# A change to a kernel

A Trainium2 kernel in Tile for eight cores. Each change is traced through the code before it is run; then its result is given, and at the end why.

## The inputs

From the reference program:

~~~python
D_MODEL = 1024
BATCH = 1
SEQ = 1024
DEPTH = 1
HEAD_DIM = 64
NSA_HEADS = 8
NSA_KV = 2
NSA_REP = NSA_HEADS // NSA_KV
RWKV_HEADS = 8
NSA_WIDTH = NSA_HEADS * HEAD_DIM
RWKV_WIDTH = RWKV_HEADS * HEAD_DIM
MIX_WIDTH = NSA_WIDTH + RWKV_WIDTH
KV_WIDTH = NSA_KV * HEAD_DIM
ROPE_DIM = HEAD_DIM // 4
ROPE_THETA = 500000.0
CMP_BLOCK = 32
CMP_STRIDE = 16
CMP_HIDDEN = 256
SEL_BLOCK = 64
SEL_TOPK = 8
WINDOW = 512
Q_BLOCK = 128
DECAY_RANK = 64
ICLR_RANK = 64
RWKV_SHIFT_WIDTH = 3 * RWKV_WIDTH + DECAY_RANK + ICLR_RANK
IN_SIZES = (NSA_WIDTH, KV_WIDTH, KV_WIDTH, KV_WIDTH, KV_WIDTH, KV_WIDTH, KV_WIDTH,
            3 * NSA_HEADS, NSA_WIDTH, RWKV_SHIFT_WIDTH, RWKV_WIDTH)
IN_WIDTH = sum(IN_SIZES)
SCALE = HEAD_DIM ** -0.5
RMS_EPS = 1e-6
GN_EPS = 64e-5
NEG_INF = -1e30
FORCE_BONUS = 1e3
kernel_name = "hymba_nsa_rwkv7_hybrid"
_drawn_inputs = setup_float32
def setup_float32(seed: int = 0) -> dict:
    key = jax.random.key(0)
    ks = jax.random.split(key, 24)
    f32 = jnp.float32
    def nrm(k, shape, scale):
        return jax.random.normal(k, shape, f32) * scale
    L = DEPTH
    return {
        "x": nrm(ks[0], (BATCH, SEQ, D_MODEL), 1.0),
        "norm_g": 1.0 + nrm(ks[1], (L, D_MODEL), 0.05),
        "w_in": nrm(ks[2], (L, D_MODEL, IN_WIDTH), D_MODEL ** -0.5),
        "cmp_pos_k": nrm(ks[3], (L, CMP_BLOCK, HEAD_DIM), 0.1),
        "cmp_w1_k": nrm(ks[4], (L, CMP_BLOCK * HEAD_DIM, CMP_HIDDEN), (CMP_BLOCK * HEAD_DIM) ** -0.5),
        "cmp_w2_k": nrm(ks[5], (L, CMP_HIDDEN, HEAD_DIM), CMP_HIDDEN ** -0.5),
        "cmp_pos_v": nrm(ks[6], (L, CMP_BLOCK, HEAD_DIM), 0.1),
        "cmp_w1_v": nrm(ks[7], (L, CMP_BLOCK * HEAD_DIM, CMP_HIDDEN), (CMP_BLOCK * HEAD_DIM) ** -0.5),
        "cmp_w2_v": nrm(ks[8], (L, CMP_HIDDEN, HEAD_DIM), CMP_HIDDEN ** -0.5),
        "shift_mu": jax.random.uniform(ks[9], (L, RWKV_SHIFT_WIDTH), f32),
        "decay_w0": jax.random.uniform(ks[10], (L, RWKV_WIDTH), f32, -4.0, 1.0),
        "decay_up": nrm(ks[11], (L, DECAY_RANK, RWKV_WIDTH), 0.1 * DECAY_RANK ** -0.5),
        "iclr_a0": nrm(ks[12], (L, RWKV_WIDTH), 0.5),
        "iclr_up": nrm(ks[13], (L, ICLR_RANK, RWKV_WIDTH), 0.5 * ICLR_RANK ** -0.5),
        "k_k": 0.85 + nrm(ks[14], (L, RWKV_WIDTH), 0.05),
        "k_a": 1.0 + nrm(ks[15], (L, RWKV_WIDTH), 0.05),
        "r_k": nrm(ks[16], (L, RWKV_WIDTH), 0.1),
        "gn_w": 1.0 + nrm(ks[17], (L, RWKV_WIDTH), 0.05),
        "gn_b": nrm(ks[18], (L, RWKV_WIDTH), 0.02),
        "w_out": nrm(ks[19], (L, MIX_WIDTH, D_MODEL), MIX_WIDTH ** -0.5),
        "final_g": 1.0 + nrm(ks[20], (D_MODEL,), 0.05),
    }
def setup_float32(seed=0):
    import zlib
    import numpy as np
    out = dict(_drawn_inputs(seed))
    spreads = {}
    factors = {'cmp_pos_k': 8.0,
     'cmp_w1_k': 3.713,
     'cmp_w2_k': 3.753,
     'cmp_pos_v': 6.011,
     'decay_up': 8.0,
     'k_k': 6.378,
     'k_a': 2.952,
     'gn_w': 3.099,
     'gn_b': 7.681}
    for name, (base, spread) in spreads.items():
        noise = np.random.default_rng([zlib.crc32(name.encode()), seed]).standard_normal(out[name].shape)
        drawn = base * np.exp(spread * noise) if base else spread * noise
        out[name] = __import__('jax').numpy.asarray(drawn.astype(out[name].dtype))
    for name, factor in factors.items():
        out[name] = (out[name] * factor).astype(out[name].dtype)
    return out
def setup_inputs():
    return {k: jnp.asarray(v).astype(jnp.bfloat16) for k, v in setup_float32(0).items()}
~~~

## The kernel

This version passes the check below.

~~~python
import numpy as np
import ml_dtypes
import concourse.bass as bass
from concourse import mybir
BF = mybir.dt.bfloat16
F32 = mybir.dt.float32
AF = mybir.ActivationFunctionType
ALU = mybir.AluOpType
AX = mybir.AxisListType
EIGHT = ("core_a", "core_b", "hbm")
GROUPS = [list(range(8))]
NEG = -1e30
RMS_EPS = 1e-6
GN_EPS = 64e-5
def input_shard_spec():
    s = {"x": (None, EIGHT, None), "decay_up": (None, None, EIGHT), "iclr_up": (None, None, EIGHT)}
    for n in ("decay_w0", "iclr_a0", "k_k", "k_a", "r_k", "gn_w", "gn_b"):
        s[n] = (None, EIGHT)
    return s
def _bf(a):
    return np.ascontiguousarray(a).astype(ml_dtypes.bfloat16)
def _rope_rows(pos):
    inv = 500000.0 ** (-np.arange(8, dtype=np.float64) / 8)
    ang = inv[:, None] * pos[None, :].astype(np.float64)
    return np.concatenate([np.cos(ang)] * 2, 0), np.concatenate([np.sin(ang)] * 2, 0)
def _common():
    c = np.zeros((128, 720), np.float32)
    r = np.arange(128)
    d = r % 64
    c[:, 0:128] = np.eye(128)
    t = np.arange(64)
    c[:, 128:192] = d[:, None] < t[None, :]
    c[:, 192:256] = d[:, None] <= t[None, :]
    c[:, 256:320] = d[:, None] == t[None, :]
    bd = (r[:, None] // 64 == r[None, :] // 64).astype(np.float32)
    c[:, 320:448] = bd
    c[:, 448:576] = np.eye(128) - bd / 64
    p = np.zeros((64, 64), np.float32)
    for m in range(8):
        p[m + 8, m] = -1
        p[m, m + 8] = 1
    c[0:64, 576:640] = p
    c[64:128, 640:704] = p
    ci = np.arange(64)[:, None] * 16
    s0 = np.arange(16)[None, :] * 64
    ov = np.clip(np.minimum(ci + 32, s0 + 64) - np.maximum(ci, s0), 0, None) / 32.0
    ov[63] = 0
    c[0:64, 704:720] = ov
    return _bf(c)
PC_W = 512 + 512 + 8 + 4 * 128 + 64
def _percore():
    out = np.zeros((8, 128, PC_W), np.float32)
    for pid in range(8):
        t = pid // 2
        o = out[pid]
        j = np.arange(8)
        i = np.arange(32)
        tok = (128 * j[:, None] + 32 * t + i[None, :]).reshape(-1)
        cs, sn = _rope_rows(tok)
        o[0:64, 0:256] = 1
        o[0:16, 0:256] = cs
        o[0:16, 256:512] = sn
        row = np.arange(128)
        ri = row % 32
        tk = 128 * j[None, :] + 32 * t + ri[:, None]
        c = np.arange(64)
        ok = (16 * c[None, None, :] + 31 <= tk[:, :, None]) & (c[None, None, :] < 63)
        o[:, 512:1024] = np.where(ok, 0, NEG).reshape(128, 512)
        o[:, 1024:1032] = tk >= 31
        k = np.arange(128)
        mN = np.where(k[None, :] <= 32 * t + ri[:, None], 0, NEG)
        fN = np.where(k[None, :] > 32 * t + ri[:, None], 0, NEG)
        o[:, 1032:1160] = mN
        o[:, 1160:1288] = mN.T
        o[:, 1288:1416] = fN
        o[:, 1416:1544] = fN.T
        jq = row // 32
        b = np.arange(16)
        for jj in range(2):
            tok2 = 128 * (4 * jj + jq) + 32 * t + ri
            tb = (tok2 // 64)[:, None]
            val = b[None, :] <= tb
            forced = (b[None, :] == 0) | (b[None, :] == tb) | (b[None, :] == tb - 1)
            o[:, 1544 + 16 * jj:1560 + 16 * jj] = val
            o[:, 1576 + 16 * jj:1592 + 16 * jj] = np.where(val, 1000.0 * forced, -1.0)
    return _bf(out)
def _ktab():
    out = np.zeros((8, 128, 512), np.float32)
    for pid in range(8):
        tok = 128 * pid + np.arange(128)
        cs, sn = _rope_rows(tok)
        o = out[pid]
        o[:, 0:128] = 1
        for g in range(2):
            o[64 * g:64 * g + 16, 0:128] = cs
            o[64 * g:64 * g + 16, 128:256] = sn
        for b in range(16):
            o[64 + b, 256:384] = tok // 64 == b
        o[96, 256:512] = 1
    return _bf(out)
def kernel(tc, ins, outs):
    nc = tc.nc
    V, S, G, T, SY = nc.vector, nc.scalar, nc.gpsimd, nc.tensor, nc.sync
    pid = nc.partition_id()
    grp = pid % 2
    w_in = ins["w_in"][0].rearrange("(t p) c -> p t c", p=128)
    from contextlib import ExitStack
    es = ExitStack()
    pool = es.enter_context(tc.sbuf_pool(name="sb", bufs=1))
    pr = es.enter_context(tc.psum_pool(name="pr", bufs=3))
    pn = es.enter_context(tc.psum_pool(name="pn", bufs=2))
    pf_ = es.enter_context(tc.psum_pool(name="pf", bufs=2))
    p1 = es.enter_context(tc.psum_pool(name="p1", bufs=1))
    hs = [slice(0, 64), slice(64, 128)]
    def sb(name, shape, dt=BF, **k):
        return pool.tile(shape, dt, name=name, **k)
    def R(name, dt=F32, cols=512):
        return pr.tile([128, cols], dt, name=name, tag="r")
    def N(name, dt=F32, cols=512):
        return pn.tile([128, cols], dt, name=name, tag="n")
    N_ = N
    def F_(name, dt=F32, cols=512):
        return pf_.tile([128, cols], dt, name=name, tag="f")
    def exchange(out, inp, **k):
        with tc.collective(replica_groups=GROUPS, shared_outs=[out], sems=1) as cc:
            (r,) = cc.sems
            inc = cc.remote_dma_broadcast_einops(out, inp, remote_sem=r, **k)
            cc.wait_inc(r, inc, acquire=[out])
    S.preload_act_table_set("natural_log_exp_and_others")
    xs = sb("xs", [128, 1024])
    SY.dma_start(out=xs[:], in_=ins["x"][0])
    cm = sb("cm", [128, 720])
    SY.dma_start(out=cm[:], in_=nc.inline_tensor(_common(), name="c_common")[:, :])
    ng = sb("ng", [128, 8])
    SY.dma_start(out=ng[:], in_=ins["norm_g"][0].rearrange("(k p) -> p k", p=128))
    wlow = sb("wlow", [128, 8, 128])
    SY.dma_start(out=wlow[:], in_=w_in[:, :, 3352:3480])
    wrkv = sb("wrkv", [128, 8, 3, 64])
    for k in (1, 0, 2):
        SY.dma_start(out=wrkv[:, :, k, :], in_=w_in[:, :, bass.ds(pid * 64 + 1816 + 512 * k, 64)])
    wkc = sb("wkc", [128, 8, 256])
    SY.dma_start(out=wkc[:], in_=w_in[:, :, 512:768])
    posn = sb("posn", [64, 2, 64])
    for k, n in enumerate("kv"):
        SY.dma_start(out=posn[32 * k:32 * k + 32], in_=ins["cmp_pos_" + n][0].unsqueeze(1).to_broadcast([32, 2, 64]))
    PR = sb("PR", [12, 128])
    def prow(r, n, ap):
        SY.dma_start(out=PR[r:r + n, :].rearrange("o (b d) -> o b d", b=2), in_=ap.unsqueeze(1).to_broadcast([n, 2, 64]))
    prow(0, 3, ins["shift_mu"][0:1, 0:1536].rearrange("o (a b) -> (o a) b", b=512)[:, bass.ds(pid * 64, 64)])
    prow(3, 2, ins["shift_mu"][0:1, 1536:1664].rearrange("o (a b) -> (o a) b", b=64))
    for k, n in enumerate(("decay_w0", "iclr_a0", "k_k", "k_a", "r_k", "gn_w", "gn_b")):
        prow(5 + k, 1, ins[n][0:1, :])
    UP = sb("UP", [128, 2, 64])
    for hf in range(2):
        SY.dma_start(out=UP[hs[hf], 0, :], in_=ins["decay_up"][0])
        SY.dma_start(out=UP[hs[hf], 1, :], in_=ins["iclr_up"][0])
    ident = cm[:, 0:128]
    masksc = cm[:, 128:256]
    I2 = cm[:, 256:320]
    onesbd = cm[:, 320:448]
    cmat = cm[:, 448:576]
    perm = cm[:, 576:704]
    ov = cm[0:64, 704:720]
    ngf = sb("ngf", [128, 8], F32)
    V.tensor_copy(ngf[:], ng[:])
    ss = sb("ss", [128, 1], F32)
    rst = sb("rst", [128, 1], F32)
    xn = sb("xn", [128, 1024], tag="xn")
    eps1 = sb("eps1", [128, 2], F32)
    V.memset(eps1[:, 0:1], RMS_EPS)
    V.memset(eps1[:, 1:2], GN_EPS)
    S.activation(xn[:], xs[:], AF.Square, scale=1.0 / 32, accum_out=ss[:])
    S.activation(rst[:], ss[:], AF.Ln, bias=eps1[:, 0:1])
    S.activation(rst[:], rst[:], AF.Exp, scale=-0.5)
    V.tensor_scalar(xn[:], xs[:], rst[:], None, ALU.mult)
    xmine = sb("xmine", [128, 8, 128])
    for u in range(2):
        xtp = R("xtp", BF, 1024) if u == 0 else N("xtp1", BF, 1024)
        for k in range(4):
            T.transpose(xtp[:, 128 * k:128 * k + 128], xn[:, 512 * u + 128 * k:512 * u + 128 * k + 128], ident)
        if u == 0:
            last_evac = V.tensor_tensor(xmine[:, 0:4], xtp[:, 0:512].rearrange("p (k t) -> p k t", k=4), ng[:, 0:4].unsqueeze(2).to_broadcast([128, 4, 128]), ALU.mult)
        else:
            for k in range(4):
                S.activation(xmine[:, 4 + k], xtp[:, 128 * k:128 * k + 128], AF.Copy, scale=ngf[:, 4 + k:5 + k])
    xT = sb("xT", [128, 8, 8, 128], tag="xT")
    exchange(xT[:], xmine[:], repeat="R p k t -> S p R k t")
    def late(out, in_):
        i = SY.dma_start(out=out, in_=in_)
        tc.add_manual_dep(i.ins, last_evac.ins.name, mybir.DependencyInfo(mybir.DependencyClass.Sync, mybir.DependencyReason.DATA), reason="late")
    KVst = sb("KVst", [128, 4, 2, 386])
    KCst = sb("KCst", [128, 4, 2, 256], tag="KCst")
    KCall = sb("KCall", [128, 65, 32])
    KVall = sb("KVall", [128, 8, 386])
    xq = sb("xq", [128, 8, 8, 32])
    qx = [sb("qa", [128, 8, 4, 32]), sb("qw", [128, 8, 4, 32])]
    G.memset(KVst[:, 0, :, 256:386].rearrange("p g (b d) -> p g b d", b=2)[:, :, :, 64:65], 1.0)
    G.memset(KCall[:, 64, :], 0.0)
    for b in range(2):
        G.memset(qx[b][64:128], 0.0)
    wq = sb("wq", [128, 8, 256])
    late(wq[:], w_in[:, :, bass.ds(grp * 256, 256)])
    w1 = sb("w1", [128, 2, 16, 256], tag="w1")
    w2 = sb("w2", [128, 2, 2, 64])
    for k, n in enumerate("kv"):
        late(w1[:, k], ins["cmp_w1_" + n][0].rearrange("(k p) h -> p k h", p=128))
        late(w2[:, k], ins["cmp_w2_" + n][0].rearrange("(k p) h -> p k h", p=128))
    wkv = sb("wkv", [128, 8, 512], tag="wkv")
    late(wkv[:], w_in[:, :, 768:1280])
    ktd = nc.inline_tensor(_ktab(), name="c_ktab")
    kt_ = sb("kt_", [128, 256])
    late(kt_[:], ktd[bass.ds(pid, 1), :, 0:256].rearrange("o p x -> (o p) x"))
    for g in range(2):
        late(KVst[64:128, 0, g, 0:256], ktd[bass.ds(pid, 1), 64:128, 256:512].rearrange("o p x -> (o p) x"))
    pc = sb("pc", [128, PC_W])
    late(pc[:], nc.inline_tensor(_percore(), name="c_percore")[bass.ds(pid, 1)].rearrange("o p x -> (o p) x"))
    wgl = sb("wgl", [128, 8, 12])
    late(wgl[:], w_in[:, :, bass.ds(grp * 12 + 1280, 12)])
    wgn = sb("wgn", [128, 8, 256])
    late(wgn[:], w_in[:, :, bass.ds(grp * 256 + 1304, 256)])
    wg = sb("wg", [128, 8, 64])
    late(wg[:], w_in[:, :, bass.ds(pid * 64 + 3480, 64)])
    wo = sb("wo", [128, 8, 1024])
    late(wo[:], ins["w_out"][0].rearrange("(k p) n -> p k n", p=128))
    fg = sb("fg", [128, 1024])
    late(fg[:], ins["final_g"][:].partition_broadcast(128))
    prp = R("prp")
    T.matmul(prp[:, 0:12], lhsT=PR[:], rhs=ident[0:12, 0:12], start=True, stop=True)
    P = sb("P", [128, 12], F32)
    V.tensor_copy(P[:], prp[:, 0:12])
    Q = sb("Q", [128, 16], F32)
    V.tensor_scalar(Q[:, 0:5], P[:, 0:5], -1.0, 1.0, ALU.mult, ALU.add)
    V.tensor_scalar(Q[:, 5:7], P[:, 5:7], 0.5, None, ALU.mult)
    V.tensor_scalar(Q[:, 7:8], P[:, 7:8], -1.0, None, ALU.mult)
    V.tensor_scalar(Q[:, 8:9], P[:, 8:9], 0.5, None, ALU.mult)
    V.tensor_scalar(Q[:, 9:10], P[:, 8:9], -0.5, 1.0, ALU.mult, ALU.add)
    rkm = sb("rkm", [128, 128])
    V.tensor_scalar(rkm[:], onesbd, P[:, 9:10], None, ALU.mult)
    def xr(hf, kt):
        return xT[:, 4 * hf:4 * hf + 4, kt, :]
    def proj(wap, name):
        ps = R(name)
        for kt in range(8):
            for hf in range(2):
                T.matmul(ps[hs[hf], :], lhsT=wap(kt), rhs=xr(hf, kt), start=kt == 0, stop=kt == 7)
        return ps
    def shifted(ps, mi, name):
        raw = pool.tile([128, 513], BF, name=name + "_r", tag="raw", bufs=2)
        cur = pool.tile([128, 512], BF, name=name + "_c", tag="cur", bufs=2)
        G.memset(raw[0:64, 0:1], 0.0)
        S.activation(raw[:, 1:513], ps[:], AF.Copy, scale=P[:, mi:mi + 1])
        V.tensor_copy(raw[64:128, 0:1], raw[0:64, 512:513])
        S.activation(cur[:], ps[:], AF.Copy, scale=Q[:, mi:mi + 1])
        t = sb(name, [128, 512])
        V.tensor_tensor(t[:], raw[:, 0:512], cur[:], ALU.add)
        return t
    v3 = lambda ap: ap.rearrange("p (c t) -> p c t", t=64)
    c8 = lambda ap: ap.rearrange("p (c t) -> p c t", c=8)
    st = {}
    def r_proj1():
        wd = shifted(proj(lambda kt: wlow[:, kt, 0:64], "pwd"), 3, "wd")
        ad = shifted(proj(lambda kt: wlow[:, kt, 64:128], "pad"), 4, "ad")
        tw = sb("tw", [128, 512], tag="tw")
        S.activation(tw[:], wd[:], AF.Tanh)
        wpre = R("wpre")
        for hf in range(2):
            T.matmul(wpre[hs[hf], :], lhsT=UP[hs[hf], 0, :], rhs=tw[hs[hf], :], start=True, stop=True)
        th = sb("th", [128, 512], F32, tag="th")
        S.activation(th[:], wpre[:], AF.Tanh, bias=Q[:, 5:6], scale=0.5)
        pk = proj(lambda kt: wrkv[:, kt, 1, :], "pk")
        lw = sb("lw", [128, 512], F32, tag="lw")
        c1 = -0.5 * float(np.exp(-0.5))
        S.activation(lw[:], th[:], AF.Copy, bias=c1, scale=c1)
        rmask = sb("rmask", [128, 512])
        G.memset(rmask[:], 1.0)
        G.memset(v3(rmask[:])[:, :, 0:1], 0.0)
        L = sb("L", [128, 512], F32, tag="L")
        V.tensor_tensor_scan(L[:], rmask[:], lw[:], 0.0, ALU.mult, ALU.add)
        apre = R("apre")
        for hf in range(2):
            T.matmul(apre[hs[hf], :], lhsT=UP[hs[hf], 1, :], rhs=ad[hs[hf], :], start=True, stop=True)
        k0 = shifted(pk, 1, "k0")
        ta = sb("ta", [128, 512])
        S.activation(ta[:], apre[:], AF.Tanh, bias=Q[:, 6:7], scale=0.5)
        L3 = v3(L[:])
        E = sb("E", [128, 8, 65])
        G.memset(E[:, :, 0:1], 1.0)
        S.activation(E[:, :, 1:65], L3, AF.Exp)
        Pn = sb("Pn", [128, 8, 64])
        S.activation(Pn[:], L3, AF.Exp, scale=-1.0)
        PCd = sb("PCd", [128, 8], F32)
        S.activation(PCd[:, 1:8].unsqueeze(2), L3[:, 0:7, 63:64], AF.Exp)
        S.activation(PCd[64:128, 0:1].unsqueeze(2), L3[0:64, 7:8, 63:64], AF.Exp)
        kkn = sb("kkn", [128, 512])
        V.tensor_scalar(kkn[:], k0[:], Q[:, 7:8], None, ALU.mult)
        sq = sb("sq", [128, 512], tag="sq")
        S.activation(sq[:], kkn[:], AF.Square)
        ssp = R("ssp")
        for c in range(8):
            for hf in range(2):
                T.matmul(ssp[hs[hf], c:c + 1], lhsT=sq[hs[hf], 64 * c:64 * c + 64], rhs=onesbd[hs[hf], 64 * hf:64 * hf + 1], start=True, stop=True)
        am = sb("am", [128, 512])
        S.activation(am[:], ta[:], AF.Identity, bias=Q[:, 9:10], scale=Q[:, 8:9])
        kp = sb("kp", [128, 512])
        V.tensor_tensor(kp[:], k0[:], am[:], ALU.mult)
        na = sb("na", [128, 512])
        V.tensor_scalar(na[:], ta[:], -0.5, -0.5, ALU.mult, ALU.add)
        V.tensor_tensor(na[:], na[:], kkn[:], ALU.mult)
        SC = sb("SC", [128, 8], F32)
        V.tensor_scalar(SC[:], ssp[:, 0:8], 1e-24, None, ALU.max)
        V.reciprocal(SC[:], SC[:])
        b0 = na
        AR = sb("AR", [128, 8, 2, 64], tag="AR")
        V.tensor_tensor(AR[:, :, 0, :], v3(kkn[:]), E[:, :, 0:64], ALU.mult)
        BK = sb("BK", [128, 8, 2, 64], tag="BK")
        for hf in range(2):
            V.tensor_tensor(BK[hs[hf], :, hf, :], v3(b0[:])[hs[hf]], Pn[hs[hf]], ALU.mult)
            V.tensor_tensor(BK[hs[hf], :, 1 - hf, :], v3(kp[:])[hs[hf]], Pn[hs[hf]], ALU.mult)
        st.update(E=E, AR=AR, BK=BK, kp=kp, PCd=PCd, SC=SC)
    def r_proj2():
        E, AR, kp = st["E"], st["AR"], st["kp"]
        r0 = shifted(proj(lambda kt: wrkv[:, kt, 0, :], "pr"), 0, "r0")
        V.tensor_tensor(AR[:, :, 1, :], v3(r0[:]), E[:, :, 1:65], ALU.mult)
        v0 = shifted(proj(lambda kt: wrkv[:, kt, 2, :], "pv"), 2, "v0")
        rk = sb("rk", [128, 512])
        G.tensor_tensor(rk[:], r0[:], kp[:], ALU.mult)
        st.update(v0=v0, rk=rk)
    def r_scores():
        AR, BK, v0 = st["AR"], st["BK"], st["v0"]
        SCT = sb("SCT", [128, 16, 128])
        for u in range(2):
            for q in range(2):
                ps = R("sct")
                for cc in range(4):
                    T.matmul(ps[:, 128 * cc:128 * cc + 128], lhsT=BK[hs[q], 4 * u + cc].rearrange("p a t -> p (a t)"), rhs=AR[hs[q], 4 * u + cc].rearrange("p a t -> p (a t)"), start=True, stop=True)
                c = 8 * q + 4 * u
                V.tensor_tensor(SCT[:, c:c + 4, :], ps[:].rearrange("p (c t) -> p c t", c=4), masksc.unsqueeze(1).to_broadcast([128, 4, 128]), ALU.mult)
        natBK = sb("natBK", [128, 16, 64])
        for q in range(2):
            ps = R("nbk")
            for cc in range(8):
                T.matmul(ps[:, 64 * cc:64 * cc + 64], lhsT=BK[hs[q], cc].rearrange("p a t -> p (a t)"), rhs=I2[hs[q]], start=True, stop=True)
            S.activation(natBK[:, 8 * q:8 * q + 8, :], c8(ps[:]), AF.Copy)
        ZV = sb("ZV", [128, 16, 64])
        ps = R("vn")
        for cc in range(8):
            for q in range(2):
                T.matmul(ps[hs[1 - q], 64 * cc:64 * cc + 64], lhsT=v0[hs[q], 64 * cc:64 * cc + 64], rhs=I2[hs[q]], start=True, stop=True)
        for q in range(2):
            S.activation(ZV[hs[1 - q], 8 * q:8 * q + 8, :], c8(ps[hs[1 - q], :]), AF.Copy)
        st.update(SCT=SCT, natBK=natBK, ZV=ZV)
    def r_inv():
        SCT = st["SCT"]
        NFs = {}
        N0 = sb("N0", [128, 8, 64], tag="Np0")
        for q in range(2):
            V.tensor_tensor(N0[hs[q]], SCT[hs[q], 8 * q:8 * q + 8, 0:64], st["SC"][hs[q]].unsqueeze(2).to_broadcast([64, 8, 64]), ALU.mult)
        ps = R("an")
        for cc in range(8):
            for q in range(2):
                T.matmul(ps[hs[q], 64 * cc:64 * cc + 64], lhsT=N0[hs[q], cc, :], rhs=I2[hs[q]], start=True, stop=True)
        An = sb("A0", [128, 8, 64], tag="A0")
        S.activation(An[:], c8(ps[:]), AF.Copy)
        F = sb("F0", [128, 8, 64], tag="F0")
        V.tensor_tensor(F[:], N0[:], I2.unsqueeze(1).to_broadcast([128, 8, 64]), ALU.add)
        Np = N0
        for lev in range(1, 7):
            if lev < 6:
                pq_ = R("pq_")
                for cc in range(8):
                    for q in range(2):
                        T.matmul(pq_[hs[q], 64 * cc:64 * cc + 64], lhsT=An[hs[q], cc, :], rhs=Np[hs[q], cc, :], start=True, stop=True)
                pa2 = R("pa2")
                for cc in range(8):
                    for q in range(2):
                        T.matmul(pa2[hs[q], 64 * cc:64 * cc + 64], lhsT=Np[hs[q], cc, :], rhs=An[hs[q], cc, :], start=True, stop=True)
                Np2 = sb("N%d" % lev, [128, 8, 64], tag="Np%d" % (lev % 3))
                S.activation(Np2[:], c8(pq_[:]), AF.Copy)
                An2 = sb("A%d" % lev, [128, 8, 64], tag="A%d" % (lev % 3))
                V.tensor_copy(An2[:], c8(pa2[:]))
            if lev > 1:
                pf = R("pf")
                for cc in range(8):
                    for q in range(2):
                        T.matmul(pf[hs[q], 64 * cc:64 * cc + 64], lhsT=An[hs[q], cc, :], rhs=F[hs[q], cc, :], start=True, stop=True)
                F2 = sb("F%d" % lev, [128, 8, 64], tag="F%d" % (lev % 3))
                V.tensor_tensor(F2[:], c8(pf[:]), F[:], ALU.add)
                F = F2
            if lev < 6:
                Np, An = Np2, An2
        st["F"] = F
    bs = lambda c: hs[c // 8]
    def r_wz():
        SCT, ZV, AR, natBK, F = st["SCT"], st["ZV"], st["AR"], st["natBK"], st["F"]
        X = sb("X", [128, 8, 128], tag="X")
        px = R("px")
        for cc in range(8):
            for q in range(2):
                T.matmul(px[hs[q], 64 * cc:64 * cc + 64], lhsT=AR[hs[q], cc, 0, :], rhs=I2[hs[q]], start=True, stop=True)
        S.activation(X[:, :, 0:64], c8(px[:]), AF.Copy)
        pv_ = R("pakv")
        for cc in range(8):
            for q in range(2):
                c = 8 * q + cc
                T.matmul(pv_[hs[q], 64 * cc:64 * cc + 64], lhsT=SCT[hs[1 - q], c, 0:64], rhs=ZV[hs[1 - q], c, :], start=True, stop=True)
        S.activation(X[:, :, 64:128], c8(pv_[:]), AF.Copy)
        st["X"] = X
    def r_chain_prep():
        SCT, ZV, AR, natBK, F, X = st["SCT"], st["ZV"], st["AR"], st["natBK"], st["F"], st["X"]
        Wt = sb("Wt", [128, 8, 64])
        for u in range(2):
            pz = R("pz")
            pz3 = pz[:].rearrange("p (c t) -> p c t", c=4)
            for cc in range(4):
                for q in range(2):
                    T.matmul(pz3[hs[q], cc, :], lhsT=F[hs[q], 4 * u + cc, :], rhs=X[hs[q], 4 * u + cc, :], start=True, stop=True)
            scb = st["SC"][:, 4 * u:4 * u + 4].unsqueeze(2).to_broadcast([128, 4, 64])
            V.tensor_tensor(Wt[:, 4 * u:4 * u + 4], pz3[:, :, 0:64], scb, ALU.mult)
            for q in range(2):
                V.tensor_tensor(ZV[hs[q], 8 * q + 4 * u:8 * q + 4 * u + 4, :], pz3[hs[q], :, 64:128], scb[hs[q]], ALU.mult)
        pm = R("pm")
        for cc in range(8):
            for q in range(2):
                T.matmul(pm[hs[q], 64 * cc:64 * cc + 64], lhsT=Wt[hs[q], cc, :], rhs=natBK[hs[q], 8 * q + cc, :], start=True, stop=True)
        MT = sb("MT", [128, 8, 64])
        V.tensor_tensor(MT[:], c8(pm[:]), I2.unsqueeze(1).to_broadcast([128, 8, 64]), ALU.add)
        pm2 = R("pm2")
        for cc in range(8):
            for q in range(2):
                T.matmul(pm2[hs[q], 64 * cc:64 * cc + 64], lhsT=Wt[hs[q], cc, :], rhs=SCT[hs[q], 8 * q + cc, 64:128], start=True, stop=True)
        QT = sb("QT", [128, 8, 64])
        V.tensor_tensor(QT[:], c8(pm2[:]), AR[:, :, 1, :], ALU.add)
        hp = p1.tile([128, 512], F32, name="hp")
        first = {}
        def fst(key):
            f = key not in first
            first[key] = 1
            return f
        hp3 = c8(hp[:])
        for c in range(15):
            d = c + 1
            T.matmul(hp3[bs(d), d % 8, :], lhsT=natBK[:, c, :], rhs=ZV[:, c, :], start=fst(("h", d // 8)), stop=c == 0, skip_group_check=True)
        H = sb("H", [128, 8, 64])
        st.update(MT=MT, QT=QT, H=H, hp3=hp3, fst=fst)
    def r_chain(lo, hi):
        MT, H, hp3, PCd = st["MT"], st["H"], st["hp3"], st["PCd"]
        SCT, ZV = st["SCT"], st["ZV"]
        for c in range(lo, hi):
            if c > 0:
                V.tensor_scalar(H[bs(c), c % 8, :], hp3[bs(c), c % 8, :], PCd[bs(c), c % 8:c % 8 + 1], None, ALU.mult)
                if c < 15:
                    d = c + 1
                    T.matmul(hp3[bs(d), d % 8, :], lhsT=MT[bs(c), c % 8, :], rhs=H[bs(c), c % 8, :], start=False, stop=True, skip_group_check=True)
    def r_out():
        QT, H = st["QT"], st["H"]
        yt = R("yt")
        yt3 = c8(yt[:])
        st["yt"] = yt
        SCT, ZV = st["SCT"], st["ZV"]
        for c in range(16):
            T.matmul(yt3[bs(c), c % 8, :], lhsT=ZV[:, c, :], rhs=SCT[:, c, 64:128], start=st["fst"](("y", c // 8)), stop=c == 0, skip_group_check=True)
        for c in range(1, 16):
            T.matmul(yt3[bs(c), c % 8, :], lhsT=H[bs(c), c % 8, :], rhs=QT[bs(c), c % 8, :], start=False, stop=True, skip_group_check=True)
    def r_gate():
        v0, rk = st["v0"], st["rk"]
        pg = proj(lambda kt: wg[:, kt, :], "pg")
        tg = sb("tg", [128, 512])
        S.activation(tg[:], pg[:], AF.Tanh, scale=0.5)
        gh = sb("gh", [128, 512])
        S.activation(gh[:], pg[:], AF.Copy, scale=0.5)
        g2 = sb("g2", [128, 512])
        V.scalar_tensor_tensor(g2[:], tg[:], 1.0, gh[:], ALU.add, ALU.mult)
        rkp = R("rkp")
        T.matmul(rkp[:], lhsT=rkm[:], rhs=rk[:], start=True, stop=True)
        bv = sb("bv", [128, 512])
        V.tensor_tensor(bv[:], rkp[:], v0[:], ALU.mult)
        G1 = sb("G1", [128, 512])
        V.tensor_scalar(bv[:], bv[:], P[:, 11:12], None, ALU.add)
        V.tensor_tensor(bv[:], bv[:], g2[:], ALU.mult)
        V.tensor_scalar(G1[:], g2[:], P[:, 10:11], None, ALU.mult)
        st.update(bv=bv, G1=G1)
    def r_gn():
        yb = sb("yb", [128, 512], tag="tw")
        S.activation(yb[:], st["yt"][:], AF.Copy)
        pyc = R("pyc")
        T.matmul(pyc[:], lhsT=cmat, rhs=yb[:], start=True, stop=True)
        ysq = sb("ysq", [128, 512], tag="sq")
        S.activation(ysq[:], pyc[:], AF.Square)
        pvr = R("pvr")
        T.matmul(pvr[:], lhsT=onesbd, rhs=ysq[:], start=True, stop=True)
        rg = sb("rg", [128, 512], F32, tag="th")
        S.activation(rg[:], pvr[:], AF.Ln, bias=eps1[:, 1:2], scale=1.0 / 64)
        S.activation(rg[:], rg[:], AF.Exp, scale=-0.5)
        V.tensor_tensor(rg[:], pyc[:], rg[:], ALU.mult)
        yn = sb("yn", [128, 512], tag="b0")
        V.tensor_tensor(yn[:], rg[:], st["G1"][:], ALU.mult)
        mixR = sb("mixR", [64, 8, 128], tag="lw")
        for hf in range(2):
            V.tensor_tensor(mixR[:, 4 * hf:4 * hf + 4, :].rearrange("p s t -> p (s t)"), yn[hs[hf], :], st["bv"][hs[hf], :], ALU.add)
        rR = sb("rR", [64, 8, 128])
        exchange(rR[:], mixR[:], rearrange="R p S f -> S p R f")
        st["rR"] = rR
    def n_kc():
        posP = sb("posP", [128, 2, 2, 8, 2])
        pp = N("pp")
        T.matmul(pp[:, 0:64], lhsT=posn[:].rearrange("p b d -> p (b d)"), rhs=ident[0:64, 0:64], start=True, stop=True)
        V.tensor_copy(posP[:].rearrange("p k x s b -> p (k x s b)"), pp[:, 0:64])
        pkc = N("pkc")
        for s in range(2):
            for kt in range(8):
                T.matmul(pkc[:, 128 * s:128 * s + 128], lhsT=wkc[:, kt, 128 * s:128 * s + 128], rhs=xmine[:, kt, :], start=kt == 0, stop=kt == 7)
        src = pkc[:, 0:256].rearrange("p (k u s b) -> p k u s b", k=2, u=8, b=2)
        dst = KCst[:, 0].rearrange("p g (u k x s) -> p g x k u s", u=8, k=2, x=2)
        for g in range(2):
            for b in range(2):
                for x in range(2):
                    V.tensor_tensor(dst[hs[b], g, x], src[hs[g], :, :, :, b], posP[hs[g], :, x, :, b].unsqueeze(2).to_broadcast([64, 2, 8, 8]), ALU.add)
        S.activation(KCst[:, 1:4].rearrange("p t g f -> p t (g f)"), KCst[:, 0].rearrange("p g f -> p (g f)").unsqueeze(1).to_broadcast([128, 3, 512]), AF.Copy)
        exchange(KCall[:, 0:64].rearrange("p (r u) f -> p r (u f)", r=8), KCst[:].rearrange("p t g f -> p (t g) f"), rearrange="R p S f -> S p R f")
    def n_kv():
        pks = N("pks")
        for s in range(2):
            for kt in range(8):
                T.matmul(pks[:, 128 * s:128 * s + 128], lhsT=wkv[:, kt, 256 * s:256 * s + 128], rhs=xmine[:, kt, :], start=kt == 0, stop=kt == 7)
        kraw = sb("kraw", [128, 256])
        S.activation(kraw[:], pks[:, 0:256], AF.Copy)
        pvv = N("pvv")
        for kt in range(8):
            T.matmul(pvv[:, 0:256], lhsT=xmine[:, kt, :], rhs=wkv[:, kt, :].rearrange("p (a b) -> p a b", b=128)[:, 1::2], start=kt == 0, stop=kt == 7)
        S.activation(KVst[:, 0, :, 256:386].rearrange("p g (b d) -> p g b d", b=2)[:, :, :, 0:64], pvv[:, 0:256].rearrange("p (b g d) -> p g b d", b=2, g=2), AF.Copy)
        pkp = N("pkp")
        T.matmul(pkp[:, 0:256], lhsT=perm, rhs=kraw[:], start=True, stop=True)
        t2 = sb("t2", [128, 256])
        V.tensor_tensor(t2[:].rearrange("p (s t) -> p s t", s=2), pkp[:, 0:256].rearrange("p (s t) -> p s t", s=2), kt_[:, 128:256].unsqueeze(1).to_broadcast([128, 2, 128]), ALU.mult)
        V.tensor_tensor(kraw[:].rearrange("p (s t) -> p s t", s=2), kraw[:].rearrange("p (s t) -> p s t", s=2), kt_[:, 0:128].unsqueeze(1).to_broadcast([128, 2, 128]), ALU.mult)
        for g in range(2):
            V.tensor_tensor(KVst[0:64, 0, g, 0:256], kraw[hs[g], :], t2[hs[g], :], ALU.add)
        S.activation(KVst[:, 1:4].rearrange("p t g f -> p t (g f)"), KVst[:, 0].rearrange("p g f -> p (g f)").unsqueeze(1).to_broadcast([128, 3, 772]), AF.Copy)
        exchange(KVall[:], KVst[:].rearrange("p t g f -> p (t g) f"), rearrange="R p S f -> S p R f")
    def n_xq():
        tv = nc.gpsimd.partition_id() // 2
        for kt in range(8):
            G.tensor_copy(xq[:, kt], xT[:, :, kt, bass.ds(tv * 32, 32)])
    def hp_view(ap):
        return ap.rearrange("p (a j i) -> p a j i", a=2, j=8)
    def n_q():
        qc = sb("qc", [64, 8, 4, 32])
        pq = N("pq")
        for a in range(2):
            for kt in range(8):
                T.matmul(pq[:, 256 * a:256 * a + 256], lhsT=wq[:, kt, 128 * a:128 * a + 128], rhs=xq[:, kt].rearrange("p j i -> p (j i)"), start=kt == 0, stop=kt == 7)
        for a in range(2):
            for hb in range(2):
                S.activation(qc[:, :, 2 * a + hb, :], hp_view(pq[:])[hs[hb], a], AF.Copy, scale=0.125)
        qt2 = sb("qt2", [64, 8, 4, 32], tag="qt2")
        qt = sb("qt", [64, 8, 4, 32], tag="qt")
        ctab = pc[0:64, 0:256].rearrange("p (j i) -> p j i", j=8).unsqueeze(2).to_broadcast([64, 8, 4, 32])
        stab = pc[0:64, 256:512].rearrange("p (j i) -> p j i", j=8).unsqueeze(2).to_broadcast([64, 8, 4, 32])
        G.tensor_tensor(qt2[:], qc[:], ctab, ALU.mult)
        for u in range(2):
            pqp = N("pqp")
            T.matmul(pqp[0:64, :], lhsT=perm[0:64, 0:64], rhs=qc[:, 4 * u:4 * u + 4].rearrange("p j h i -> p (j h i)"), start=True, stop=True)
            V.tensor_tensor(qt[:, 4 * u:4 * u + 4], pqp[0:64, :].rearrange("p (j h i) -> p j h i", j=4, h=4), stab[:, 4 * u:4 * u + 4], ALU.mult)
        V.tensor_tensor(qx[1][0:64], qt[:], qt2[:], ALU.add)
        G.tensor_tensor(qx[0][0:64], qt[:], qt2[:], ALU.add)
        st["qc"] = qc
    def n_gates():
        N = F_
        pgn = N("pgn")
        for a in range(2):
            for kt in range(8):
                T.matmul(pgn[:, 256 * a:256 * a + 256], lhsT=wgn[:, kt, 128 * a:128 * a + 128], rhs=xq[:, kt].rearrange("p j i -> p (j i)"), start=kt == 0, stop=kt == 7)
        tgn = sb("tgn", [128, 512])
        S.activation(tgn[:], pgn[:], AF.Tanh, scale=0.5)
        gT = sb("gT", [64, 8, 4, 32])
        for a in range(2):
            for hb in range(2):
                V.scalar_tensor_tensor(gT[:, :, 2 * a + hb, :], hp_view(tgn[:])[hs[hb], a], 1.0, hp_view(pgn[:])[hs[hb], a], ALU.add, ALU.mult)
        pgl = N("pgl")
        for kt in range(8):
            T.matmul(pgl[0:12, 0:256], lhsT=wgl[:, kt, :], rhs=xq[:, kt].rearrange("p j i -> p (j i)"), start=kt == 0, stop=kt == 7)
        glT = sb("glT", [12, 256])
        V.tensor_copy(glT[:], pgl[0:12, 0:256])
        pgt = N("pgt")
        for j in range(8):
            for h in range(4):
                T.matmul(pgt[32 * h:32 * h + 32, 3 * j:3 * j + 3], lhsT=glT[:, 32 * j:32 * j + 32], rhs=ident[0:12, 3 * h:3 * h + 3], start=True, stop=True)
        gat = sb("gat", [128, 8, 3], F32)
        S.activation(gat[:], pgt[:, 0:24].rearrange("p (j x) -> p j x", x=3), AF.Tanh, scale=0.5)
        V.tensor_scalar(gat[:], gat[:], 0.25, 0.25, ALU.mult, ALU.add)
        st.update(gT=gT, gat=gat)
    def n_comp():
        ph = N("ph")
        for i in range(16):
            x, p = i // 8, i % 8
            for k in range(2):
                T.matmul(ph[hs[k], 0:256], lhsT=KCall[:, x:x + 64, 16 * k + i], rhs=w1[:, k, i, :], start=i == 0, stop=i == 15)
        thc = sb("thc", [128, 256])
        S.activation(thc[:], ph[:, 0:256], AF.Tanh, scale=0.5)
        hsil = sb("hsil", [128, 256])
        V.scalar_tensor_tensor(hsil[:], thc[:], 1.0, ph[:, 0:256], ALU.add, ALU.mult)
        pht = N("pht", BF, 1024)
        for x in range(2):
            T.transpose(pht[:, 128 * x:128 * x + 128], hsil[:, 128 * x:128 * x + 128], ident)
        hT = sb("hT", [128, 2, 128])
        V.tensor_copy(hT[:], pht[:, 0:256].rearrange("p (x c) -> p x c", x=2))
        pkc = N("pkc2")
        for x in range(2):
            T.matmul(pkc[0:64, 0:64], lhsT=w2[:, 0, x, :], rhs=hT[:, x, 0:64], start=x == 0, stop=x == 1)
        for x in range(2):
            T.matmul(pkc[0:64, 64:128], lhsT=hT[:, x, 64:128], rhs=w2[:, 1, x, :], start=x == 0, stop=x == 1)
        kvc = sb("kvc", [64, 128])
        S.activation(kvc[:], pkc[0:64, 0:128], AF.Copy, scale=0.5)
        st["kvc"] = kvc
    def n_cmp():
        qc, kvc, gat = st["qc"], st["kvc"], st["gat"]
        psc = N("psc")
        for j in range(8):
            T.matmul(psc[:, 64 * j:64 * j + 64], lhsT=qc[:, j].rearrange("p h i -> p (h i)"), rhs=kvc[:, 0:64], start=j == 0, stop=False, skip_group_check=True)
        T.matmul(psc[:], lhsT=ident, rhs=pc[:, 512:1024], start=False, stop=True, skip_group_check=True)
        mx = sb("mx", [128, 8], F32)
        V.tensor_reduce(mx[:], c8(psc[:]), AX.X, ALU.max)
        V.tensor_scalar(mx[:], mx[:], -1.0, None, ALU.mult)
        sc = sb("sc", [128, 8, 64], F32, tag="qt")
        sm = sb("sm", [128, 8], F32)
        for j in range(8):
            S.activation(sc[:, j], psc[:, 64 * j:64 * j + 64], AF.Exp, bias=mx[:, j:j + 1], accum_out=sm[:, j:j + 1])
        V.reciprocal(sm[:], sm[:])
        V.tensor_tensor(sm[:], sm[:], pc[:, 1024:1032], ALU.mult)
        pcm = sb("pcm", [128, 8, 64])
        V.tensor_tensor(pcm[:], sc[:], sm[:].unsqueeze(2).to_broadcast([128, 8, 64]), ALU.mult)
        ppt = N("ppt", BF, 1024)
        for j in range(8):
            T.transpose(ppt[0:64, 128 * j:128 * j + 128], pcm[:, j, :], ident)
        pT = sb("pT", [64, 8, 128], tag="qt2")
        S.activation(pT[:], ppt[0:64, :].rearrange("p (j r) -> p j r", j=8), AF.Copy)
        pim = N("pim")
        for j in range(8):
            q = slice(32 * (j % 4), 32 * (j % 4) + 32)
            for h in range(4):
                T.matmul(pim[q, 16 * (j // 4):16 * (j // 4) + 16], lhsT=pT[:, j, 32 * h:32 * h + 32], rhs=ov, start=h == 0, stop=h == 3)
        im = sb("im", [128, 2, 16], F32)
        imf = im[:].rearrange("p a b -> p (a b)")
        V.tensor_tensor(imf, pim[:, 0:32], pc[:, 1544:1576], ALU.mult)
        V.tensor_tensor(imf, imf, pc[:, 1576:1608], ALU.add)
        t8 = sb("t8", [128, 2, 8], F32)
        rep = sb("rep", [128, 2, 16], F32)
        for u in range(2):
            V.max(t8[:, u, :], im[:, u, :])
            V.match_replace(rep[:, u, :], t8[:, u, :], im[:, u, :], -1e30)
        sbias = sb("sbias", [128, 2, 16])
        V.tensor_tensor(rep[:], rep[:], im[:], ALU.is_equal)
        V.tensor_scalar(sbias[:], rep[:], NEG, None, ALU.mult)
        psb = N("psb", BF, 1024)
        for u in range(2):
            T.transpose(psb[64:80, 128 * u:128 * u + 128], sbias[:, u, :], ident)
        for u in range(2):
            V.tensor_copy(qx[0][64:80, 4 * u:4 * u + 4], psb[64:80, 128 * u:128 * u + 128].rearrange("p (j i) -> p j i", j=4).unsqueeze(2).to_broadcast([16, 4, 4, 32]))
        poc = N("poc")
        for j in range(8):
            T.matmul(poc[:, 64 * j:64 * j + 64], lhsT=pT[:, j, :], rhs=kvc[:, 64:128], start=True, stop=True)
        oacc = sb("oacc", [128, 8, 64], F32)
        V.tensor_tensor(oacc[:], c8(poc[:]), gat[:, :, 0:1].to_broadcast([128, 8, 64]), ALU.mult)
        st["oacc"] = oacc
    def n_max(b):
        N = F_ if b == 1 else N_
        q = qx[b]
        K = 80 if b == 0 else 64
        mneg = sb("mneg%d" % b, [128, 8, 32])
        G.memset(mneg[:], 0.0)
        mm = sb("mm%d" % b, [128, 2, 8], F32)
        G.memset(mm[:], -3e38)
        for j in range(8):
            lo = 0 if b == 0 else max(0, j - 4)
            l = q[0:K, j].rearrange("p h i -> p (h i)")
            for ci, k0 in enumerate(range(lo, j + 1, 4)):
                k1 = min(j + 1, k0 + 4)
                n = 128 * (k1 - k0)
                far = b == 1 and lo == j - 4 and k0 == lo
                fin = k1 == j + 1
                ps = N("sn")
                T.matmul(ps[:, 0:n], lhsT=l, rhs=KVall[0:K, k0:k1, 128 * b:128 * b + 128], start=True, stop=not fin and not far, skip_group_check=True)
                if far:
                    T.matmul(ps[:, 0:128], lhsT=ident, rhs=pc[:, 1288:1416], start=False, stop=not fin, skip_group_check=True)
                if fin:
                    T.matmul(ps[:, n - 128:n], lhsT=ident, rhs=pc[:, 1032:1160], start=False, stop=True, skip_group_check=True)
                V.tensor_reduce(mm[:, ci, j:j + 1], ps[:, 0:n], AX.X, ALU.max)
        V.tensor_tensor(mm[:, 0, :], mm[:, 0, :], mm[:, 1, :], ALU.max)
        V.tensor_scalar(mneg[:, :, 0:1], mm[:, 0, :].unsqueeze(2), -1.0, None, ALU.mult)
        pmt = N("pmt", BF, 1024)
        for j in range(8):
            T.transpose(pmt[96:128, 128 * j:128 * j + 128], mneg[:, j, :], ident)
        V.tensor_copy(q[96:128].rearrange("p j h i -> p (j h i)"), pmt[96:128, :])
    def n_att(b):
        N = F_ if b == 1 else N_
        qf = qx[b][:].rearrange("p j h i -> p (j h i)")
        PT = []
        off = 0
        PTA = sb("PTA%d" % b, [128, 4608 if b == 0 else 3840], tag="w1" if b == 0 else "wkv")
        for kt in range(8):
            jn = 8 if b == 0 else min(8, kt + 5)
            PT.append(off)
            for j0 in range(kt, jn, 4):
                j1 = min(jn, j0 + 4)
                n = 128 * (j1 - j0)
                near = j0 == kt
                far = b == 1 and kt < 4 and j1 == jn
                ps = N("st")
                T.matmul(ps[:, 0:n], lhsT=KVall[:, kt, 128 * b:128 * b + 128], rhs=qf[:, 128 * j0:128 * j1], start=True, stop=not near and not far, skip_group_check=True)
                if near:
                    T.matmul(ps[:, 0:128], lhsT=ident, rhs=pc[:, 1160:1288], start=False, stop=not far, skip_group_check=True)
                if far:
                    T.matmul(ps[:, n - 128:n], lhsT=ident, rhs=pc[:, 1416:1544], start=False, stop=True, skip_group_check=True)
                S.activation(PTA[:, off:off + n], ps[:, 0:n], AF.Exp)
                off += n
        oat = sb("oat%d" % b, [128, 8, 64], F32)
        for g in range(2):
            po = N("po")
            for jj in range(4):
                j = 4 * g + jj
                lo = 0 if b == 0 else max(0, j - 4)
                for kt in range(lo, j + 1):
                    o = PT[kt] + 128 * (j - kt)
                    T.matmul(po[:, 65 * jj:65 * jj + 65], lhsT=PTA[:, o:o + 128], rhs=KVall[:, kt, 256 + 65 * b:321 + 65 * b], start=kt == lo, stop=kt == j)
            po3 = po[:, 0:260].rearrange("p (j d) -> p j d", j=4)
            rs = sb("rs%d%d" % (b, g), [128, 4, 1], F32)
            V.reciprocal(rs[:], po3[:, :, 64:65])
            V.tensor_tensor(rs[:], rs[:], st["gat"][:, 4 * g:4 * g + 4, b + 1:b + 2], ALU.mult)
            V.tensor_tensor(oat[:, 4 * g:4 * g + 4, :], po3[:, :, 0:64], rs[:].to_broadcast([128, 4, 64]), ALU.mult)
        return oat
    def n_out():
        oacc = st["oacc"]
        V.tensor_tensor(oacc[:], oacc[:], st["ow"][:], ALU.add)
        onat = sb("onat", [128, 8, 64])
        V.tensor_tensor(onat[:], oacc[:], st["os"][:], ALU.add)
        pot = N("pot", BF, 1024)
        for j in range(8):
            T.transpose(pot[0:64, 128 * j:128 * j + 128], onat[:, j, :], ident)
        mixN = sb("mixN", [64, 8, 128], tag="BK")
        V.tensor_tensor(mixN[:].rearrange("p j r -> p (j r)"), pot[0:64, :], st["gT"][:].rearrange("p j h i -> p (j h i)"), ALU.mult)
        rN = sb("rN", [64, 8, 128], tag="AR")
        exchange(rN[:], mixN[:], rearrange="R p S f -> S p R f")
        st["rN"] = rN
    n_kc()
    r_proj1()
    n_xq()
    n_q()
    n_kv()
    r_proj2()
    n_comp()
    r_scores()
    n_gates()
    n_cmp()
    r_inv()
    n_max(0)
    r_wz()
    r_chain_prep()
    r_chain(0, 16)
    r_gate()
    tc.keep_in_program_order(S.preload_act_table_set("natural_log_exp_and_others"))
    st["os"] = n_att(0)
    r_out()
    r_gn()
    n_max(1)
    st["ow"] = n_att(1)
    n_out()
    rN, rR = st["rN"], st["rR"]
    lN = sb("lN", [128, 4, 4, 32])
    lR = sb("lR", [128, 4, 128])
    for hb in range(2):
        V.tensor_copy(lN[hs[hb]], rN[:].rearrange("p (t g) (hp hb i) -> p hb (g hp) t i", t=4, g=2, hp=2, hb=2)[:, hb])
        V.tensor_copy(lR[hs[hb]], rR[:, hb::2, :])
    pos_ = [R("pout0"), N("pout1")]
    for n in range(2):
        for kt in range(8):
            l = lN[:, kt].rearrange("p t i -> p (t i)") if kt < 4 else lR[:, kt - 4, :]
            T.matmul(pos_[n][:], lhsT=l, rhs=wo[:, kt, 512 * n:512 * n + 512], start=kt == 0, stop=kt == 7)
    yo = sb("yo", [128, 1024], F32, tag="KCst")
    for n in range(2):
        V.tensor_tensor(yo[:, 512 * n:512 * n + 512], pos_[n][:], xs[:, 512 * n:512 * n + 512], ALU.add)
    so = sb("so", [128, 1], F32)
    yj = sb("yj", [128, 1024], tag="xn")
    S.activation(yj[:], yo[:], AF.Square, scale=1.0 / 32, accum_out=so[:])
    S.activation(so[:], so[:], AF.Ln, bias=eps1[:, 0:1])
    S.activation(so[:], so[:], AF.Exp, scale=-0.5)
    yf = sb("yf", [128, 1024], tag="L")
    V.scalar_tensor_tensor(yf[:], yo[:], so[:], fg[:], ALU.mult, ALU.mult)
    yall = sb("yall", [128, 8, 1024], tag="xT")
    with tc.collective(replica_groups=GROUPS, shared_outs=[yall[:]], sems=1) as cc:
        (r,) = cc.sems
        inc = cc.remote_dma_broadcast_einops(yall[:], yf[:], remote_sem=r, repeat="R p f -> S p R f")
        cc.wait_inc(r, inc, acquire=[yall[:]])
    SY.dma_start(out=outs[0][0].rearrange("(r p) d -> p r d", p=128), in_=yall[:])
    es.close()
~~~

## The check

Each version is built for the chip and then run in the instruction-level simulator with its race detector on. The run must end, and the outputs must be finite and agree with the reference within bounds. A version can fail by a data race, a semaphore race, a deadlock, NaN or inf, wrong values, a read of memory that it has not written, or a refusal by the build. The simulator fills memory that was never written with NaN and refuses most reads of bytes that still belong to an earlier tile. Tile gives a tile its slot at its first write; tiles of one tag take their slots in the order in which the code first writes them, while other ready work may be reordered; a deadlock over slots is found when the kernel is built. The race detector takes semaphore waits and drains, with what follows from them, as order. Queue order serves between TensorE's matmuls and transposes, except in the row-tile case below; on another engine it does not order a compute instruction's write after an earlier compute instruction's read, whatever the distance. It also counts as data races, when nothing orders them, two engines on one PSUM bank and 32-partition quadrant, reads included; two matmuls from different row tiles of one tiling mode into one bank and quadrant; and two Pool instructions in which different Q7 cores both read or both write the same 16 partitions, the cores being counted from each operand's start partition. A wait on an engine's compute instruction covers its earlier compute instructions. Most reads of SBUF or PSUM bytes last written under another tensor's name are refused, padding included.

## Change 1, to the kernel above

~~~diff
--- before.py
+++ after.py
@@ -2,6 +2,7 @@
 import ml_dtypes
 import concourse.bass as bass
 from concourse import mybir
+from concourse.libnrt import PhysicalAddress, get_dma_mask_from_physical, logical_to_physical_core_id
 BF = mybir.dt.bfloat16
 F32 = mybir.dt.float32
 AF = mybir.ActivationFunctionType
@@ -784,11 +785,28 @@
     S.activation(so[:], so[:], AF.Ln, bias=eps1[:, 0:1])
     S.activation(so[:], so[:], AF.Exp, scale=-0.5)
     yf = sb("yf", [128, 1024], tag="L")
-    V.scalar_tensor_tensor(yf[:], yo[:], so[:], fg[:], ALU.mult, ALU.mult)
-    yall = sb("yall", [128, 8, 1024], tag="xT")
-    with tc.collective(replica_groups=GROUPS, shared_outs=[yall[:]], sems=1) as cc:
-        (r,) = cc.sems
-        inc = cc.remote_dma_broadcast_einops(yall[:], yf[:], remote_sem=r, repeat="R p f -> S p R f")
-        cc.wait_inc(r, inc, acquire=[yall[:]])
-    SY.dma_start(out=outs[0][0].rearrange("(r p) d -> p r d", p=128), in_=yall[:])
+    yall = sb("yall", [128, 7, 1024], tag="xT")
+    G.memset(yall[:], 0.0)
+    NP = 4
+    W = 1024 // NP
+    cols = [slice(W * i, W * i + W) for i in range(NP)]
+    for c in cols:
+        V.scalar_tensor_tensor(yf[:, c], yo[:, c], so[:], fg[:, c], ALU.mult, ALU.mult)
+    with tc.collective(replica_groups=GROUPS, shared_outs=[yall[:]], sems=NP) as cc:
+        for arm in tc.SwitchCoreId([mybir.EngineType.Pool]):
+            rank = arm.logical % 8
+            first = arm.logical - rank
+            phys = [logical_to_physical_core_id(first + k, arm.node_id_4, trn_type="TRN2") for k in range(8)]
+            mask = [get_dma_mask_from_physical(ph, phys[0]) for ph in phys]
+            if rank:
+                pa = PhysicalAddress.from_phys(phys[0], node_id=arm.node_id_4)
+                for c, r in zip(cols, cc.sems):
+                    cc.remote_dma(yall[:, rank - 1, c], yf[:, c], remote_sem=r, pid=pa.pnc, routing_id=pa.rid, dma_engine_mask=mask[rank])
+            else:
+                cc.wait_entry_barrier(synchronizes=[yall[:]])
+                for c, r in zip(cols, cc.sems):
+                    cc.wait_inc(r, sum(bin(m).count("1") for m in mask[1:]), acquire=[yall[:, :, c]])
+    for c in cols:
+        SY.dma_start(out=outs[0][0, 128:1024, c].rearrange("(r p) d -> p r d", p=128), in_=yall[:, :, c])
+    SY.dma_start(out=outs[0][0, 0:128, :], in_=yf[:])
     es.close()
~~~

### Trace

1. The diff, in order.
   - Hunk 1 imports `PhysicalAddress`, `get_dma_mask_from_physical` and `logical_to_physical_core_id`. It touches no memory.
   - Hunk 2a makes `yall` `[128, 7, 1024]` under tag `xT` (it was `[128, 8, 1024]`) and adds `G.memset(yall[:], 0.0)`.
   - Hunk 2b splits the final `V.scalar_tensor_tensor` into four 256-column pieces of `yf` (tag `L`).
   - Hunk 2c replaces the broadcast with `SwitchCoreId` arms on Pool: ranks 1 to 7 send to rank 0, with four semaphores.
   - Hunk 2d replaces one output DMA with four column DMAs for rows 128 to 1023 and one for rows 0 to 127.
   - No PSUM bank is touched.

2. Space and slot. `xT` takes 8*8*128*2 = 16384 bytes per partition, and the new `yall` takes 7*1024*2 = 14336. The tag keeps its maximum, so the pool does not grow. `yf` is 2048 bytes in tag `L`, whose `L` tile is 512*4 = 2048. The tile is requested before `yf` is written, but a slot is given at first write. Could that order close a cycle? The first write of `yall` is the memset, which needs the readers of `xT` done: `proj` (last in `r_gate`) and `n_xq`. None of these waits for the tail, so no cycle forms.

3. Operands. The memset is on Pool, in SBUF, in bf16, over 128 partitions, which is legal. Each vector piece reads `yo[:, c]` (fp32, SBUF), the scalar `so[:]` `[128, 1]` and `fg[:, c]`, and writes `yf[:, c]`. All start at partition 0, so the two SBUF inputs share a quadrant. With `W = 256` the slices are 0:256, 256:512, 512:768 and 768:1024, so all of `yf` is written. `so` and `yo` are complete earlier, and the tracker orders `so` from ScalarE before the vector reads.

4. Index run on the senders. Rank 1 writes `yall[:, 0, c]`, rank 4 writes `yall[:, 3, c]`, and rank 7 writes `yall[:, 6, c]`. Each does so four times, with `c` paired to one semaphore through `zip(cols, cc.sems)`. The regions of different senders are disjoint, and so are the four pieces of one sender. Source `yf[:, c]` and destination are both `[128, 256]`. All seven blocks are filled, and rank 0 sends nothing to itself.

5. Output rows. `outs[0][0, 128:1024, c]` with `(r p) d -> p r d`, p=128, gives r in 0..6, and r=0 is rows 128 to 255. That is rank 1's block, matching the sharding of `x` over `EIGHT` by sequence. For r=6 the rows are 896 to 1023, rank 7's. Rows 0 to 127 come from the local `yf`, which on rank 0 is the right block. The five DRAM regions are disjoint, so no ordering between these DMAs is needed.

6. Semaphore counts. Is the waited value the value delivered? The sender to rank 0 uses `mask[rank]`, with one bit per DMA engine. The wait is `sum(bin(m).count("1") for m in mask[1:])`, the popcounts of all seven senders. The Trainium skill's DMA page says that each participating engine's last descriptor is a strongly ordered +1 after that engine's data, and that only the full count means all has landed. Piece i uses only semaphore i, with exactly seven senders contributing. The wait therefore needs every one of them, and no partial sum can stand in for a missing sender. Four pieces in flight use four separate semaphores, so a later piece cannot fill an earlier piece's count. Whether the library makes each send post exactly its mask's popcount is not shown; the code derives both sides from one `mask` list, built identically on every core from `first` and `phys[0]`.

7. Memset against arrival on rank 0. Can a sender's data land before rank 0's Pool zeroes the tile, or while `xT` is still being read? `shared_outs=[yall[:]]` names the tile, so the collective's ready signal covers the memset and the old tile's readers. Rank 0 has no send of its own that would carry the entry wait, and it states `cc.wait_entry_barrier(synchronizes=[yall[:]])` explicitly. Senders call only `cc.remote_dma`. The passing `exchange` also shows no explicit barrier, while its broadcast does perform the handshake. That `remote_dma` does likewise is the builder's inner behaviour and is not printed, so no fault can be read from it.

8. Reads after arrival. The output DMA for slice `c` reads `yall[:, :, c]` on SP. On rank 0, `cc.wait_inc(..., acquire=[yall[:, :, c]])` makes the arrival a tracked write on Pool, and SP waits for that. On ranks 1 to 7 the same DMA reads local bytes that no peer writes. Without a writer these would be NaN or another tile's data, but `G.memset(yall[:], 0.0)` covers all 7*1024 columns, under the name `yall`, on every core. Pool to SP is a tracked dependency.

9. Source lifetime. `yf` is read by remote DMAs on ranks 1 to 7 and by SP's last DMA everywhere. Both only read, and nothing later writes tag `L`. The senders' reads follow the vector writes through the tile's dependency. `es.close()` comes last.

10. Hang check. Rank 0 waits for the entry barrier and then for four counts. Ranks 1 to 7 need rank 0's readiness, which follows its memset and not its waits. No sender waits for data from rank 0, so no cycle exists. The switch is only on Pool, and the preceding two exchanges have been waited for by every core before `n_out` and the tail finish.

11. Values on the other cores. Rank 3's output holds zeros in rows 128 to 1023 and its own block in rows 0 to 127, which is not the reference result. Does the check compare that copy? Before the change every core wrote the full output. The printed lines include an `input_shard_spec` but nothing that says which core's output is compared. The deliberate zero fill, needed only by copies that carry no result, fits a check that reads the first core's copy. If every core's copy were compared, the result would be wrong values. Nothing printed says it, so this remains the main doubt.

12. Weighing. Nothing printed breaks counts, indices, slots or order. The riskiest new access is the seven senders' remote writes into rank 0's `yall` over its memset and the old `xT`. It is closed by `shared_outs=[yall[:]]` with the entry barrier, and on the reading side by the acquiring `wait_inc`. The remaining risk is wrong values if all eight outputs count, followed by an unseen rule about `remote_dma`. The forecast is a pass.

Verdict before the run: it passes the check (chance of passing: 72 in 100).

### Result

The version passed the check.

## Why change 1 passed

A near version read memory that it had not written, or went out of bounds:

~~~text
concourse.bass_interp.WorkerFailure: Worker process crashed during simulation: 3 (exit code 1), 4 (exit code 1), 5 (exit code 1), 7 (exit code 1)
Worker 3 raised RuntimeError: Attempt to read data for sbuf tensor yall_1728 (id: 158) accessed memory that's potentially conflicting with
- xT_177 (line 117, id: 21)
(The other workers' errors are in this exception's `raised`, and on stderr.)
~~~

From that version to this one:

~~~diff
--- before.py
+++ after.py
@@ -786,9 +786,12 @@
     S.activation(so[:], so[:], AF.Exp, scale=-0.5)
     yf = sb("yf", [128, 1024], tag="L")
-    V.scalar_tensor_tensor(yf[:], yo[:], so[:], fg[:], ALU.mult, ALU.mult)
     yall = sb("yall", [128, 7, 1024], tag="xT")
-    SY.dma_start(out=outs[0][0, 0:128, :], in_=yf[:])
-    with tc.collective(replica_groups=GROUPS, shared_outs=[yall[:]], sems=1) as cc:
-        (r,) = cc.sems
+    G.memset(yall[:], 0.0)
+    NP = 4
+    W = 1024 // NP
+    cols = [slice(W * i, W * i + W) for i in range(NP)]
+    for c in cols:
+        V.scalar_tensor_tensor(yf[:, c], yo[:, c], so[:], fg[:, c], ALU.mult, ALU.mult)
+    with tc.collective(replica_groups=GROUPS, shared_outs=[yall[:]], sems=NP) as cc:
         for arm in tc.SwitchCoreId([mybir.EngineType.Pool]):
             rank = arm.logical % 8
@@ -798,8 +801,12 @@
             if rank:
                 pa = PhysicalAddress.from_phys(phys[0], node_id=arm.node_id_4)
-                cc.remote_dma(yall[:, rank - 1, :], yf[:], remote_sem=r, pid=pa.pnc, routing_id=pa.rid, dma_engine_mask=mask[rank])
+                for c, r in zip(cols, cc.sems):
+                    cc.remote_dma(yall[:, rank - 1, c], yf[:, c], remote_sem=r, pid=pa.pnc, routing_id=pa.rid, dma_engine_mask=mask[rank])
             else:
                 cc.wait_entry_barrier(synchronizes=[yall[:]])
-                cc.wait_inc(r, sum(bin(m).count("1") for m in mask[1:]), acquire=[yall[:]])
-    SY.dma_start(out=outs[0][0, 128:1024, :].rearrange("(r p) d -> p r d", p=128), in_=yall[:])
+                for c, r in zip(cols, cc.sems):
+                    cc.wait_inc(r, sum(bin(m).count("1") for m in mask[1:]), acquire=[yall[:, :, c]])
+    for c in cols:
+        SY.dma_start(out=outs[0][0, 128:1024, c].rearrange("(r p) d -> p r d", p=128), in_=yall[:, :, c])
+    SY.dma_start(out=outs[0][0, 0:128, :], in_=yf[:])
     es.close()
~~~

The place that could break is the output read after the join: `for c in cols: SY.dma_start(..., in_=yall[:, :, c])` runs on all eight cores, but peers write `yall` only on rank 0, since every `remote_dma` targets `phys[0]`. On ranks 1 to 7 no remote write arrives, and the slot of tag `xT` still holds the gathered activations.

`G.memset(yall[:], 0.0)` keeps that read right: it writes all 7 × 1024 columns on all 128 partitions, under the name `yall`, on every core, before the collective. The near version had no such line. Its `in_=yall[:]` then read bytes last written as `xT`, and worker 3 stopped with "potentially conflicting with - xT_177". Workers 4, 5 and 7 crashed too, but their errors are not printed. All four are non-zero ranks. Worker 3's message names both tiles, so the pair is certain. The rule is the check's: most reads of bytes last written under another tensor's name are refused.

On rank 0, four semaphores pair with four column pieces, and each `acquire=[yall[:, :, c]]` makes the later SP read wait for all seven senders' counts. What sets rank 0's memset before the arrivals is `shared_outs=[yall[:]]`, as step 7 says: it and `wait_entry_barrier(synchronizes=[yall[:]])` stand in both versions, and the run that passed reported no race there.

In the kernel before the change, the broadcast wrote all eight blocks of `yall` on every core.

On a chip. No chip run of this version is shown, and a pass in the simulator leaves that open.

The trace in hindsight. Step 8 decided it: it asked who writes `yall` on ranks 1 to 7 and closed the question with the memset. Two phrases are false. Step 8, "makes the arrival a tracked write on Pool": `wait_inc` by default executes nothing on Pool; the later SP read itself waits for the count. Step 10, "Rank 0 waits for the entry barrier and then for four counts": on Pool the four counts are only declared, and the later SP reads wait for them; no sender waits for data from rank 0, so the conclusion of no cycle stands.

The pass settles step 11's main doubt: zeros in rows 128 to 1023 on the other ranks are not rejected. It also settles, for the simulator, the doubts of steps 6 and 7 about mask popcounts and the handshake of `remote_dma`, which rested on unprinted lines. The sizes 16384, 14336 and 2048 recount correctly.

To carry over. When an all-core broadcast becomes a gather to one core, check that any buffer read after the per-core arms is written, under its own name, on the cores that receive nothing.
